# A change to a kernel

A Trainium2 kernel in raw Bass. Each change is traced through the code before it is run; then its result is given, and at the end why.

## The inputs

From the reference program:

~~~python
D_MODEL = 1024
BATCH = 1
SEQ = 1024
DEPTH = 1
DEC_BATCH = 8
DEC_SEQ = 4
PAST_LEN = 8192
PAGE_SIZE = 128
MIX_WIDTH = (3 * D_MODEL) // 2
GROUP_WIDTH = MIX_WIDTH // 3
RET_HEADS = 4
RET_DK = GROUP_WIDTH // RET_HEADS
RET_DV = GROUP_WIDTH // RET_HEADS
RET_CHUNK = 128
LRU_WIDTH = GROUP_WIDTH
LRU_BLOCKS = 8
LRU_BLOCK_W = LRU_WIDTH // LRU_BLOCKS
LRU_C = 8.0
CONV_W = 4
SWA_HEADS = 4
SWA_KV_HEADS = 2
SWA_GROUP = SWA_HEADS // SWA_KV_HEADS
SWA_HEAD_DIM = GROUP_WIDTH // SWA_HEADS
WINDOW = 128
NORM_EPS = 1e-6
NEG_INF = -1e30
SPLIT_SIZES = (RET_HEADS * RET_DK, RET_HEADS * RET_DK, RET_HEADS * RET_DV, RET_HEADS * RET_DV,
               LRU_WIDTH, LRU_WIDTH,
               SWA_HEADS * SWA_HEAD_DIM, SWA_KV_HEADS * SWA_HEAD_DIM, SWA_KV_HEADS * SWA_HEAD_DIM,
               SWA_HEADS * SWA_HEAD_DIM)
IN_WIDTH = sum(SPLIT_SIZES)
SPLIT_IDX = tuple(sum(SPLIT_SIZES[:i + 1]) for i in range(len(SPLIT_SIZES) - 1))
_drawn_inputs = setup_inputs
def setup_inputs(seed: int = 0) -> dict:
    key = jax.random.key(seed)
    ks = jax.random.split(key, 24)
    f32 = jnp.float32
    nrm = lambda k, shape: jax.random.normal(k, shape, dtype=f32)
    u = jax.random.uniform(ks[19], (DEPTH, LRU_WIDTH), dtype=f32, minval=0.9, maxval=0.999)
    p = jnp.power(u, 1.0 / LRU_C)
    lru_lambda = jnp.log(p) - jnp.log1p(-p)
    return {
        'x_prompt': nrm(ks[0], (BATCH, SEQ, D_MODEL)),
        'x_sample': nrm(ks[1], (DEC_BATCH, DEC_SEQ, D_MODEL)),
        'state_ret': 0.5 * nrm(ks[2], (DEPTH, DEC_BATCH, RET_HEADS, RET_DK, RET_DV)),
        'state_lru': 0.5 * nrm(ks[3], (DEPTH, DEC_BATCH, LRU_WIDTH)),
        'state_conv': nrm(ks[4], (DEPTH, DEC_BATCH, CONV_W - 1, LRU_WIDTH)),
        'cache_swa_k': nrm(ks[5], (DEPTH, DEC_BATCH, WINDOW, SWA_KV_HEADS, SWA_HEAD_DIM)),
        'cache_swa_v': nrm(ks[6], (DEPTH, DEC_BATCH, WINDOW, SWA_KV_HEADS, SWA_HEAD_DIM)),
        'norm_g': 1.0 + 0.02 * nrm(ks[7], (DEPTH, D_MODEL)),
        'w_in': nrm(ks[8], (DEPTH, D_MODEL, IN_WIDTH)) * D_MODEL ** -0.5,
        'w_out': nrm(ks[9], (DEPTH, MIX_WIDTH, D_MODEL)) * MIX_WIDTH ** -0.5,
        'ret_norm_g': 1.0 + 0.02 * nrm(ks[10], (DEPTH, RET_HEADS * RET_DV)),
        'conv_w': nrm(ks[11], (DEPTH, CONV_W, LRU_WIDTH)) * CONV_W ** -0.5,
        'conv_b': 0.02 * nrm(ks[12], (DEPTH, LRU_WIDTH)),
        'w_rgate': nrm(ks[13], (DEPTH, LRU_BLOCKS, LRU_BLOCK_W, LRU_BLOCK_W)) * LRU_BLOCK_W ** -0.5,
        'b_rgate': 0.02 * nrm(ks[14], (DEPTH, LRU_WIDTH)),
        'w_igate': nrm(ks[15], (DEPTH, LRU_BLOCKS, LRU_BLOCK_W, LRU_BLOCK_W)) * LRU_BLOCK_W ** -0.5,
        'b_igate': 0.02 * nrm(ks[16], (DEPTH, LRU_WIDTH)),
        'lru_lambda': lru_lambda,
        'q_norm_g': 1.0 + 0.02 * nrm(ks[17], (DEPTH, SWA_HEAD_DIM)),
        'k_norm_g': 1.0 + 0.02 * nrm(ks[18], (DEPTH, SWA_HEAD_DIM)),
        'attn_sinks': nrm(ks[20], (DEPTH, SWA_HEADS)),
    }
def setup_inputs(seed=0):
    import zlib
    import numpy as np
    out = dict(_drawn_inputs(seed))
    spreads = {}
    factors = {'ret_norm_g': 23.288,
     'b_rgate': 8.0,
     'b_igate': 7.087,
     'q_norm_g': 49.637,
     'k_norm_g': 9.03,
     'attn_sinks': 64.0}
    for name, (base, spread) in spreads.items():
        noise = np.random.default_rng([zlib.crc32(name.encode()), seed]).standard_normal(out[name].shape)
        drawn = base * np.exp(spread * noise) if base else spread * noise
        out[name] = __import__('jax').numpy.asarray(drawn.astype(out[name].dtype))
    for name, factor in factors.items():
        out[name] = (out[name] * factor).astype(out[name].dtype)
    return out
~~~

## The kernel

This version passes the check below. Parts that the changes do not touch are left out, as marked.

~~~python
from contextlib import ExitStack
import numpy as np
import concourse.bass as bass
from concourse import mybir
F32 = mybir.dt.float32
F32R = mybir.dt.float32r
ALU = mybir.AluOpType
ACT = mybir.ActivationFunctionType
AX = mybir.AxisListType
P = 128
D = 1024
SEQ = 1024
DB, DS = 8, 4
NS = DB * DS
TOK = SEQ + NS
NT = SEQ // P
KD = D // P
GW = 512
H = 4
DH = GW // H
KM = 3 * GW // P
W_IN = 9 * GW
PIECES = 4
UNIT = 256
NU = W_IN // UNIT
CH = TOK // 3
# ... lines 27 to 33 left out
UNITS = [("qk", 0), ("qk", 1), ("v", 0), ("v", 1), ("qk", 2), ("qk", 3), ("gB", 0), ("xb", 0),
# ... lines 35 to 46 stand in the diff
        return "kn_set" if kind == "kvC" else "qn_set", 9 * i + j + 1
    if kind == "gA":
        return "mix_g", 6 * i + j + 1
    if kind == "xb":
        return "xb_set", 6 * i + j + 1
    return "act_freed", sum(UNITS[v][0] not in ("kvC", "qC", "gA", "xb") for v, _ in GROUPS[:FIRST_GROUP[u] + j + 1])
K_ORDER = [*range(H, KM), *range(H)]
# ... lines 54 to 61 stand in the diff
N_CC = C_BIAS + 4 * P
def layer(nc, io):
    gammas = [float(1.0 - 2.0 ** (-5.0 - h)) for h in range(H)]
    with ExitStack() as ctx:
        def sb(name, shape, dt=F32, scope=ctx):
            return scope.enter_context(nc.sbuf_tensor(name, shape, dt))
# ... lines 68 to 70 left out
        h_hi = big[:, 0:KD * TOK].rearrange("p (k n) -> p k n", k=KD)
        h_lo = big[:, KD * TOK:2 * KD * TOK].rearrange("p (k n) -> p k n", k=KD)
        w_base = 2 * KD * TOK
        wsz = KD * UNIT
        def w_part(slot, part):
            a = w_base + (2 * slot + part) * wsz
            return big[:, a:a + wsz]
        def wo_part(i, part):
# ... lines 79 to 86 stand in the diff
        gain = sb("gain", [P, 2, DH])
# ... lines 88 to 92 left out
        junk = sb("junk", [P, UNIT])
# ... lines 94 to 98 left out
        xs = [flat[:, c * KD * CH:(c + 1) * KD * CH].rearrange("p (k n) -> p k n", k=KD) for c in range(3)]
# ... lines 100 to 102 left out
        with ExitStack() as r:
# ... lines 104 to 106 left out
            s0 = sb("s0", [P, DB, DH], scope=r)
# ... lines 108 to 114 left out
            S = sb("S", [P, 2, P], scope=r)
# ... lines 116 to 141 left out
            kn = sb("kn", [P, 2, DH], scope=r)
# ... lines 143 to 154 left out
        bb = [ctx.enter_context(nc.psum_tensor(f"branch{i}", [P, 512], F32)) for i in range(5)]
# ... lines 156 to 158 left out
        names = """par_in ident_in ident_32_in const_in cr_in wg_in cc_in raw_in s0_in kcache_in vcache_in
# ... lines 160 to 167 stand in the diff
            lru_set xb_set a2_set tails_turned tails_copied
# ... lines 169 to 174 left out
        S_ = {n: sem(n) for n in names}
        def stat_col(i, n=1):
            return stat[:, i:i + n]
        def proj_bank(g):
            return (pb[0], pb[1], pb[2], bb[0], pb[0], pb[1])[g] if g < 6 else pb[(g + 2) % 3]
# ... lines 180 to 192 left out
        def x_part(c, k0, k1):
            return io["x_T"][c][:, k0 * CH:k1 * CH].rearrange("p (k n) -> p k n", k=k1 - k0)
        @block.sync
        def _(sp):
            def store(dst, src, name):
# ... lines 198 to 207 stand in the diff
                    S_["vcache_in"], 16)
            def load_x(g):
                c, f = divmod(g, KD)
                sp.dma_start(x_res[:, g % 3, :], io["x_T"][c][:, f * CH:(f + 1) * CH]).then_inc(
# ... lines 212 to 221 stand in the diff
                        S_[f"x_in{4 * c + q}"], 16)
# ... lines 223 to 266 left out
            for half in range(2):
                if half:
                    sp.wait_ge(S_["biased"], 8)
# ... lines 270 to 275 stand in the diff
                    if t < NT:
# ... lines 277 to 279 left out
                    for b in range(DB):
                        rows = slice(b * DS, (b + 1) * DS)
# ... lines 282 to 289 stand in the diff
                if i >= 4:
                    sp.wait_ge(S_["w_hi_set"], PIECES * NU + i - 3)
# ... lines 292 to 307 left out
        RET_UNIT = {3: 0, 4: 1, 5: 2, 6: 3}
# ... lines 309 to 317 left out
        def att_slot(u, s):
# ... lines 319 to 325 left out
                return 1, s + 30
# ... lines 327 to 346 stand in the diff
                    pe.matmul(bb[1][:, 0:P], ones[:], ones[:], start=True, stop=True)
                for c in range(3):
                    banks = [proj_bank(2 * c), proj_bank(2 * c + 1)]
                    cols = slice(c * CH, (c + 1) * CH)
# ... lines 351 to 370 stand in the diff
                              start=True, stop=True).then_inc(S_["spread"], 1)
                pe.matmul(bb[0][:, 0:NS], ones[0:32, :], dgs[0:32, NT, :], start=True,
                          stop=True).then_inc(S_["spread"], 1)
            def group_half(u, j, half):
                g = FIRST_GROUP[u] + j
                bank = proj_bank(g)
                if half == 0:
                    if j == 0:
                        pe.wait_ge(S_["w_lo_set"], PIECES * (u + 1))
# ... lines 380 to 393 stand in the diff
                        mt, c = j // 3, j % 3
# ... lines 395 to 400 left out
            def ret_one(m):
# ... lines 402 to 406 left out
                    pe.wait_ge(S_["ident_in"], 16)
                if m > 0:
                    pe.wait_ge(S_["masked"], m)
                    pe.wait_ge(S_["kdec_set"], m)
                pe.matmul(bb[0][0:n, 0:n], qk[hd][:, 1, cols], qk[hd][:, 0, cols], start=True,
                          stop=True).then_inc(S_["scores_done"], 1)
                pe.transpose(bb[0][0:n, P:2 * P], qk[hd][:, 1, cols], ident[:]).then_inc(S_["kturn_done"], 1)
            def ret_two(m):
# ... lines 415 to 459 left out
            def ret_three(m):
                hd, c = divmod(m, 9)
                if c < NT:
# ... lines 463 to 468 stand in the diff
                    pe.wait_ge(S_["mix_a"], m)
                    pe.wait_ge(S_["ones_set"], 1)
# ... lines 471 to 486 left out
# ... lines 487 to 492 stand in the diff
            def turn_k(n9):
                t = n9 % 9
                n = tile_rows(t)
                pe.wait_ge(S_["kn_set"], n9 + 1)
                if n9 > 0:
                    pe.wait_ge(S_["kT_set"], n9)
                    if n9 >= 9:
                        pe.wait_ge(S_["qT_set"], 9)
                else:
                    pe.wait_ge(S_["gates_read"], 48)
                pe.transpose(bb[0][:, 0:n], kn[0:n, n9 % 2, :], ident[0:n, 0:n]).then_inc(S_["kT_done"], 1)
# ... lines 504 to 536 left out
            def att_values(half, t):
# ... lines 538 to 545 left out
                mm.then_inc(S_["av_done"], 1)
            def sample_q(half):
# ... lines 548 to 553 stand in the diff
                        pe.wait_ge(S_["tails_copied"], 1)
# ... lines 555 to 604 left out
            def side(u, s):
                if u in RET_UNIT and s < 12:
# ... lines 607 to 613 left out
                    if s < 9:
# ... lines 615 to 622 stand in the diff
                    lru_gates(LRU_AT["last"][u, s], (2,))
                if (u, s) == TAILS_AT:
# ... lines 625 to 634 stand in the diff
# ... lines 635 to 669 left out
        def _(act):
            def w_hi(u, piece):
                if u == 0:
                    act.wait_ge(S_[f"w0_in{piece}"], 16)
# ... lines 674 to 680 stand in the diff
                for p, (k0, _) in enumerate(FIRST_PIECES if c == 0 else ((0, 2), (2, 4), (4, 6), (6, 8))):
# ... lines 682 to 688 stand in the diff
                act.activation(x, x, ACT.Square, accum_out=row_ss[0:tile_rows(t), t:t + 1]).then_inc(S_["sq_set"], 1)
# ... lines 690 to 698 left out
            def gate_silu(r):
                act.wait_ge(S_["row_set"], r + 1)
                row = 4 + r
                act.activation(mixed[:, row, :], mixed[:, row, :], ACT.Silu).then_inc(S_["gate_set"], 1)
            def ga_gate(e):
# ... lines 704 to 723 stand in the diff
# ... lines 724 to 789 left out
            def lru_sqrt(f):
                act.wait_ge(S_["m2_set"], f + 1)
                act.activation(rgs[:, f % 2, :], tt[:], ACT.Sqrt, scale=0.25).then_inc(S_["m_set"], 1)
            def k_stat(u, j):
# ... lines 794 to 807 stand in the diff
                               scale=rcol[0:n, j:j + 1]).then_inc(S_["k_ss"], 1)
            def k_copy(n9):
                half, t = divmod(n9, 9)
                n = tile_rows(t)
                act.wait_ge(S_["kT_done"], n9 + 1)
                act.activation(kT[:, half, chunk_cols(t)], bb[0][:, 0:n], ACT.Copy).then_inc(S_["kT_set"], 1)
            def q_stat(u, j):
# ... lines 815 to 826 stand in the diff
# ... lines 827 to 879 left out
            def side(u, s):
                if s in w_at(u) and u + 1 < NU:
# ... lines 882 to 893 stand in the diff
# ... lines 894 to 913 left out
                if (u, s) in LRU_AT["decay"]:
# ... lines 915 to 924 stand in the diff
                    act.wait_ge(S_["tails_turned"], 1)
# ... lines 926 to 932 stand in the diff
                    act.wait_ge(S_["smix_c"], 2)
# ... lines 934 to 937 left out
                if c >= 2:
                    act.wait_ge(S_["y_done"], KD * (c - 1))
                rows = M_ROWS[piece]
# ... lines 941 to 953 stand in the diff
# ... lines 954 to 964 left out
# ... lines 965 to 972 stand in the diff
# ... lines 973 to 975 left out
# ... lines 976 to 981 stand in the diff
                for piece in range(2):
                    m_high(c, piece)
        @block.vector
        def _(dve):
# ... lines 986 to 990 left out
            def w_low(u, piece):
                dve.wait_ge(S_["w_hi_set"], PIECES * u + piece + 1)
                cols = w_cols(u, piece)
                dve.tensor_tensor(w_part(u % 2, 1)[:, cols], raw[:, cols], w_part(u % 2, 0)[:, cols].bitcast(F32),
                                  ALU.subtract).then_inc(S_["w_lo_set"], 1)
# ... lines 996 to 1002 stand in the diff
# ... lines 1003 to 1013 left out
                dve.tensor_scalar(ecol, ecol, EPS, None, ALU.mult).then_inc(S_["ecol_set"], 1)
# ... lines 1015 to 1023 left out
                dve.tensor_tensor(mixed[:, 4 + r, :], mixed[:, 4 + r, :], rb[:], ALU.mult).then_inc(S_["row_set"], 1)
            def xb_row(u, j):
# ... lines 1026 to 1028 left out
                if f == 0 and c == 0:
                    dve.wait_ge(S_["mix_a"], 36)
# ... lines 1031 to 1037 stand in the diff
                                      rb[:, SEQ:TOK].rearrange("p (b i) -> p b i", b=DB), ALU.mult)
                dve.tensor_tensor(xb[:, i, 3 + c * CH:3 + c * CH + n], bank[:, 0:n], rb[:, c * CH:c * CH + n],
# ... lines 1040 to 1046 stand in the diff
                cols = slice((j % 3) * CH, (j % 3 + 1) * CH)
                dve.tensor_tensor(bank[:, 0:CH], bank[:, 0:CH], rb[:, cols], ALU.mult).then_inc(S_["ga_set"], 1)
# ... lines 1049 to 1078 left out
            def ret_state(m):
                hd, c = divmod(m, 9)
                dve.wait_ge(S_["kv_done"], m + 1)
                dve.wait_ge(S_["o_done"], m + 1)
                if c == 0:
                    if hd >= 2:
                        dve.wait_ge(S_["stored_ret"], 32 * (hd - 1))
                    ins = dve.tensor_copy(S[:, hd % 2, :], bb[3][:, 0:DH])
                elif c < NT:
                    ins = dve.scalar_tensor_tensor(out=S[:, hd % 2, :], in0=S[:, hd % 2, :],
                                                   scalar=float(gammas[hd] ** P), in1=bb[3][:, 0:DH],
                                                   op0=ALU.mult, op1=ALU.add)
                else:
                    for g, bank in enumerate(state_banks(m)):
                        part = s0[:, 2 * g:2 * g + 2, :].rearrange("p b e -> p (b e)")
                        ins = dve.scalar_tensor_tensor(out=part, in0=part, scalar=float(gammas[hd] ** DS), in1=bank,
                                                       op0=ALU.mult, op1=ALU.add)
                ins.then_inc(S_["s_set"], 1)
            def ret_cross(m):
                dve.wait_ge(S_["cross_done"], m // 9 + 1)
                dve.tensor_copy(cross[:], bb[1 + m % 2][:, P:P + DH]).then_inc(S_["cross_set"], 1)
            def ret_mix(m):
                hd, c = divmod(m, 9)
                dve.wait_ge(S_["oT_done"], m + 1)
                g = par[:, PAR["ret_g"] + hd:PAR["ret_g"] + hd + 1]
                if c < NT:
                    dve.tensor_scalar(mixed[:, hd, chunk_cols(c)], bb[4][:, 0:P], g, None, ALU.mult).then_inc(
                        S_["mix_a"], 1)
                else:
                    link(dve.scalar_tensor_tensor(out=o_rs[:, 0, :], in0=bb[4][:, 0:NS], scalar=1.0 / DH,
                                                  in1=erow[:], op0=ALU.mult, op1=ALU.add))
                    dve.reciprocal(o_rs[:, 0, :], o_rs[:, 0, :]).then_inc(S_["o_ms"], 1)
                    dve.wait_ge(S_["o_set"], m + 1)
                    dve.wait_ge(S_["o_root"], hd + 1)
                    dve.scalar_tensor_tensor(out=mixed[:, hd, SEQ:TOK], in0=o_nrm[:, m % 2, 0:NS], scalar=g,
                                             in1=o_rs[:, 1, :], op0=ALU.mult, op1=ALU.mult).then_inc(
                                                 S_["mix_a"], 1)
# ... lines 1116 to 1131 left out
                link(dve.tensor_scalar(half_b[:], par[:, PAR["b_r"]:PAR["b_r"] + 2 * H], 0.5, None, ALU.mult))
# ... lines 1133 to 1179 left out
            def k_norm(u, j):
# ... lines 1181 to 1185 left out
                if n9 >= 2:
# ... lines 1187 to 1193 stand in the diff
                half = UNITS[u][1]
                n = tile_rows(j)
                g, n9 = FIRST_GROUP[u] + j, 9 * half + j
# ... lines 1197 to 1206 stand in the diff
            def wo_low(i):
# ... lines 1208 to 1283 left out
            def side(u, s):
                if s - 1 in w_at(u) and u + 1 < NU:
                    w_low(u + 1, w_at(u).index(s - 1))
                if u in RET_UNIT and s < 12:
# ... lines 1288 to 1290 left out
                    if 1 <= s < 9:
# ... lines 1292 to 1301 stand in the diff
                    scale_diagonals()
# ... lines 1303 to 1318 left out
                if (u, s) in LRU_AT["scan"]:
# ... lines 1320 to 1326 stand in the diff
                    x_lo(0, k)
            for c in range(1, 3):
                for k in range(KD):
# ... lines 1330 to 1343 stand in the diff
                        q_norm(u, j)
# ... lines 1345 to 1472 left out
    for half in range(2):
# ... lines 1474 to 1482 left out
def laid_out(x):
    f = {k: np.asarray(v) for k, v in x.items()}
    base = {"qk0": 0, "v": 1024, "gA": 1536, "xb": 2048, "gB": 2560, "qC": 3072, "kC": 3584, "vC": 3840, "gC": 4096}
    w = f["w_in"][0]
    units = []
    for kind, i in UNITS:
# ... lines 1489 to 1496 left out
    par = np.zeros((P, N_PAR), np.float32)
    def put(name, rows):
        par[:, PAR[name]:PAR[name] + rows.shape[0]] = rows.T
# ... lines 1500 to 1502 left out
    b_r, b_i = f["b_rgate"].reshape(H, P), f["b_igate"].reshape(H, P)
# ... lines 1504 to 1510 stand in the diff
            par[r, PAR["sink_s"] + half] = f["attn_sinks"][0, 2 * half + r // DS % 2]
    wg = np.zeros((P, H, P), np.float32)
    r_blocks, i_blocks = f["w_rgate"][0], f["w_igate"][0]
    for h in range(H):
        wg[:64, h] = np.concatenate([r_blocks[2 * h], i_blocks[2 * h]], axis=1)
# ... lines 1516 to 1526 stand in the diff
        "cache_kT": f["cache_swa_k"][0].transpose(2, 3, 0, 1).reshape(2, P, DB * WINDOW), "cache_v": f["cache_swa_v"][0], **constants(),
    }
OUTS = {"y_T": (3, KD, P, CH), "p_ret": (H, DH, DH), "p_lru": (1, GW), "p_conv": (3, GW),
# ... lines 1530 to 1539 left out
    io = {k: nc.dram_tensor(k, v.shape, F32, kind="ExternalInput").ap() for k, v in arrays.items()}
    for name, shape in OUTS.items():
        io[name] = nc.dram_tensor(f"out_{name}", shape, F32, kind="ExternalOutput").ap()
# ... lines 1543 to 1545 left out
    parts = [y[:SEQ], y[SEQ:], *(r[f"out_{name}"] for name in list(OUTS)[1:])]
    return tuple(np.ascontiguousarray(a).reshape(shape) for a, shape in zip(parts, SHAPES))
~~~

## The check

Each version is built for the chip and then run in the instruction-level simulator with its race detector on. The run must end, and the outputs must be finite and agree with the reference within bounds. A version can fail by a data race, a semaphore race, a deadlock, NaN or inf, wrong values, a read of memory that it has not written, or a refusal by the build. The simulator fills memory that was never written with NaN and refuses most reads of bytes that still belong to an earlier tile.

## Change 1, to the kernel above

~~~diff
--- before.py
+++ after.py
@@ -35,12 +35,14 @@
          ("xb", 1), ("gB", 1), ("gC", 0), ("gC", 1), ("kvC", 0), ("qC", 0), ("kvC", 1), ("qC", 1),
          ("gA", 0), ("gA", 1)]
 TOKEN_MAJOR = ("v", "kvC", "qC")
-FIRST_PIECES = ((0, 2), (2, 4), (4, 6), (6, 8))
+FIRST_PIECES = ((0, 1), (1, 3), (3, 5), (5, 8))
 def n_groups(u):
     return NT + 1 if UNITS[u][0] in TOKEN_MAJOR else 6
-FOLDS = [u for u in range(NU) if UNITS[u][0] in TOKEN_MAJOR]
+TOKEN_UNITS = [u for u in range(NU) if UNITS[u][0] in TOKEN_MAJOR]
 FIRST_GROUP = [sum(n_groups(v) for v in range(u)) for u in range(NU + 1)]
 GROUPS = [(u, j) for u in range(NU) for j in range(n_groups(u))]
+def done(g):
+    return sum(UNITS[u][0] not in TOKEN_MAJOR or j < NT for u, j in GROUPS[:g + 1])
 def freed(u, j):
     kind, i = UNITS[u]
     if kind in ("kvC", "qC"):
@@ -54,8 +56,8 @@
 M_ROWS = (slice(H, KM), slice(0, H))
 def m_count(c, piece):
     return 2 * c + piece + 1
-PAR = {"ret_g": 0, "conv_w": 4, "conv_b": 20, "b_r": 24, "b_i": 28, "lam": 32, "sink": 36, "sink_s": 40, "norm_g": 42}
-N_PAR = 50
+PAR = {"ret_g": 0, "conv_w": 4, "conv_b": 20, "b_r": 24, "b_i": 28, "lam": 32, "sink": 36, "sink_s": 40}
+N_PAR = 42
 C_MASK, C_QDEC, C_KDEC, C_MASKS, C_QDECS, C_VSEL, C_FOLD = 0, 512, 1024, 1028, 1156, 1284, 1292
 N_CR = 1324
 C_BIASS, C_BIAS = 0, 2 * AKEYS
@@ -79,8 +81,10 @@
             a = w_base + 2 * D * i if i < 2 else (i - 2) * 2 * D if i < KM - 2 else \
                 w_base + 2 * wsz + (i - KM + 2) * 2 * D
             return big[:, a + part * D:a + (part + 1) * D]
-        h_samp = sb("h_samp", [P, KD, 2 * NS], F32R)
-        raw = sb("raw", [P, wsz])
+        h_s = sb("h_s", [P, KD, NS])
+        hold = sb("hold", [P, UNIT])
+        lead = sb("lead", [P, KD + wsz])
+        ng, raw = lead[:, 0:KD], lead[:, KD:]
         ident = sb("ident", [P, P])
         ones = sb("ones", [P, P])
         par = sb("par", [P, N_PAR])
@@ -160,8 +164,8 @@
             w0_in0 w0_in1 w0_in2 w0_in3 x_in0 x_in1 x_in2 x_in3 x_in4 x_in5 x_in6 x_in7 x_in8 x_in9 x_in10 x_in11
             xt_in0 xt_in1 xt_in2 xt_in3 xt_in4 xt_in5 xt_in6 xt_in7 xt_in8 x_again0 x_again1 x_again2 wo_in0 wo_in1 wo_in2 wo_in3
             stored_cache stored_ret stored_tails stored_kv stored_y0 stored_y1 stored_y2
-            ones_set h_hi_set h_lo_set hs_set v_part sq_set e9_set rcol_set ecol_set diag_set spread rb_set
-            row_set gate_set ga_set ga_silu w_hi_set w_lo_set proj_done act_freed fold_set folded
+            ones_set h_hi_set h_lo_set hs_set v_part pre_done held hold_part sq_set e9_set rcol_set ecol_set diag_set spread rb_set
+            row_set gate_set ga_set ga_silu w_hi_set w_lo_set proj_done act_freed
             scores_done kturn_done masked kdec_set qdec_set vsel_set o_done kv_done s_set cross_done cross_set
             o_ss o_pow o_ms o_root o_set oT_done mix_a
             lam_exp decay_set conv_set gates_done gates_read exp_set m2_set m_set
@@ -198,10 +202,11 @@
                 sp.dma_start(dst, src).then_inc(S_[name], 16)
                 n_stores[name] = n_stores.get(name, 0) + 16
             def load_w(u):
-                if u > 0:
-                    sp.wait_ge(S_["w_hi_set"], PIECES * u)
-                    sp.wait_ge(S_["w_lo_set"], PIECES * u)
-                sp.dma_start(raw[:], io["w_units"][u]).then_inc(S_["raw_in"], 16)
+                sp.wait_ge(S_["w_hi_set"], PIECES * u)
+                sp.wait_ge(S_["w_lo_set"], PIECES * u)
+                if u - 1 in TOKEN_UNITS:
+                    sp.wait_ge(S_["pre_done"], TOKEN_UNITS.index(u - 1) + 1)
+                sp.dma_start(raw[:], io["w_units"][u - 1]).then_inc(S_["raw_in"], 16)
             def load_cache(half):
                 sp.dma_start(kcT[:].rearrange("p b w -> p (b w)"), io["cache_kT"][half]).then_inc(S_["kcache_in"], 16)
                 sp.dma_start(cache[:], io["cache_v"][:, :, half].rearrange("b w d -> w b d")).then_inc(
@@ -212,10 +217,14 @@
                     S_[f"x_again{g % 3}"], 16)
             for p, (k0, k1) in enumerate(FIRST_PIECES):
                 cols = slice(k0 * UNIT, k1 * UNIT)
-                sp.dma_start(raw[:, cols], io["w_units"][0][:, cols]).then_inc(S_[f"w0_in{p}"], 16)
                 if p == 0:
-                    sp.dma_start(par[:], io["params"]).then_inc(S_["par_in"], 16)
-                sp.dma_start(xs[0][:, k0:k1, :], x_part(0, k0, k1)).then_inc(S_[f"x_in{p}"], 16)
+                    sp.dma_start(lead[:, 0:KD + k1 * UNIT], io["w_first0"]).then_inc(S_["w0_in0"], 16)
+                else:
+                    sp.dma_start(raw[:, cols], io[f"w_first{p}"]).then_inc(S_[f"w0_in{p}"], 16)
+                if p > 1:
+                    sp.dma_start(xs[0][:, k0:k1, :].rearrange("p k n -> p (k n)"), io[f"x_first{p}"]).then_inc(
+                        S_[f"x_in{p}"], 16)
+            sp.dma_start(par[:], io["params"]).then_inc(S_["par_in"], 16)
             for c in range(1, 3):
                 for q in range(4):
                     sp.dma_start(xs[c][:, 2 * q:2 * q + 2, :], x_part(c, 2 * q, 2 * q + 2)).then_inc(
@@ -270,6 +279,7 @@
                     sp.dma_start(cc[:, C_BIAS:N_CC], io["c_att"][:, N_CC:N_CC + 4 * P]).then_inc(S_["cc_in"], 16)
                     sp.wait_ge(S_["sav_done"], 1)
                     load_cache(1)
+                    load_w(16)
                 for t in (NT - 1, NT):
                     n9 = 9 * half + t
                     sp.wait_ge(S_["kn_set"], n9 + 1)
@@ -282,8 +292,6 @@
                         store(io["s_k"][b, WINDOW - DS:WINDOW, half], kn[rows, n9 % 2, :], "stored_kv")
                         store(io["s_v"][b, WINDOW - DS:WINDOW, half], v_c[rows, half, t, :], "stored_kv")
                 load_w(15 + 2 * half)
-                if half == 0:
-                    load_w(16)
             sp.wait_ge(S_["w_hi_set"], PIECES * NU)
             sp.wait_ge(S_["w_lo_set"], PIECES * NU)
             for i, k in enumerate(K_ORDER):
@@ -327,20 +335,34 @@
             return None
         def state_banks(m):
             return bb[0][:, UNIT:], bb[3][:, 0:UNIT], bb[4][:, UNIT:], bb[2 - m % 2][:, UNIT:]
-        WARM = 11
+        WARM = 8
         @block.tensor
         def _(pe):
             def three_pass(out, a_hi, a_lo, b_hi, b_lo, first, last):
                 pe.matmul(out, a_lo, b_hi, start=first, stop=False)
                 pe.matmul(out, a_hi, b_lo, start=False, stop=False)
                 return pe.matmul(out, a_hi, b_hi, start=False, stop=last)
-            def sample_pass(out, a, b_hi, b_lo, first, last):
-                if first:
-                    pe.matmul(out[0:2 * NS, :], a, b_hi, start=True, stop=False)
-                mm = pe.matmul(out[0:NS, :], a[:, 0:NS], b_lo, start=False, stop=False)
-                if not first:
-                    mm = pe.matmul(out[0:2 * NS, :], a, b_hi, start=False, stop=last)
-                return mm
+            def sample_rows(u):
+                i = TOKEN_UNITS.index(u)
+                pe.wait_ge(S_["raw_in"], 16 * u)
+                if i == 0:
+                    pe.wait_ge(S_["hs_set"], 1)
+                else:
+                    pe.wait_ge(S_["held"], i)
+                if i == 1:
+                    pe.wait_ge(S_["rb_set"], 5)
+                if i == 2:
+                    pe.wait_ge(S_["gates_read"], 48)
+                if i == 3:
+                    pe.wait_ge(S_["tails_copied"], 1)
+                if i == 5:
+                    pe.wait_ge(S_["smix_c"], 1)
+                for k in range(KD):
+                    for g in range(4):
+                        mm = pe.matmul(bb[4][32 * g:32 * g + NS, 0:64], h_s[:, k, :],
+                                       raw[:, k * UNIT + 64 * g:k * UNIT + 64 * g + 64], start=(k == 0),
+                                       stop=(k == KD - 1))
+                mm.then_inc(S_["pre_done"], 1)
             def first_unit():
                 pe.wait_ge(S_["ones_set"], 1)
                 for _ in range(WARM):
@@ -351,20 +373,28 @@
                     if c == 2:
                         pe.wait_ge(S_["act_freed"], 2)
                     for k in range(KD):
+                        parts = [[w_part(0, i)[:, k * UNIT + mt * P:k * UNIT + (mt + 1) * P] for i in range(2)]
+                                 for mt in range(2)]
                         pe.wait_ge(S_["h_hi_set"], KD * c + k + 1)
-                        pe.wait_ge(S_["h_lo_set"], KD * c + k + 1)
                         for p, (k0, _) in enumerate(FIRST_PIECES):
                             if c == 0 and k == k0:
                                 pe.wait_ge(S_["w_hi_set"], p + 1)
+                        for mt in range(2):
+                            pe.matmul(banks[mt][:, 0:CH], parts[mt][0], h_hi[:, k, cols], start=(k == 0), stop=False)
+                        for p, (k0, _) in enumerate(FIRST_PIECES):
+                            if c == 0 and k == k0:
                                 pe.wait_ge(S_["w_lo_set"], p + 1)
                         for mt in range(2):
-                            w = [w_part(0, i)[:, k * UNIT + mt * P:k * UNIT + (mt + 1) * P] for i in range(2)]
-                            mm = three_pass(banks[mt][:, 0:CH], w[0], w[1], h_hi[:, k, cols], h_lo[:, k, cols],
-                                            k == 0, k == KD - 1)
+                            pe.matmul(banks[mt][:, 0:CH], parts[mt][1], h_hi[:, k, cols], start=False, stop=False)
+                        pe.wait_ge(S_["h_lo_set"], KD * c + k + 1)
+                        for mt in range(2):
+                            mm = pe.matmul(banks[mt][:, 0:CH], parts[mt][0], h_lo[:, k, cols], start=False,
+                                           stop=(k == KD - 1))
                             if k == KD - 1:
                                 mm.then_inc(S_["proj_done"], 1)
             def spread_scale():
                 pe.wait_ge(S_["diag_set"], 1)
+                pe.wait_ge(S_["held"], 1)
                 for r in range(4):
                     rows = slice(32 * r, 32 * r + 32)
                     pe.matmul(bb[1 + r][:, 0:32 * NT], ones[rows, :], dgs[rows, 0:NT, :].rearrange("p t n -> p (t n)"),
@@ -380,14 +410,15 @@
                         pe.wait_ge(S_["w_hi_set"], PIECES * (u + 1))
                     name, n = freed(*GROUPS[g - 3])
                     pe.wait_ge(S_[name], n)
+                if UNITS[u][0] in TOKEN_MAJOR and j == NT:
+                    if u + 1 in TOKEN_UNITS and half == 1:
+                        sample_rows(u + 1)
+                    return
                 for k in range(4 * half, 4 * half + 4):
                     if UNITS[u][0] in TOKEN_MAJOR:
                         n = tile_rows(j)
                         cols = chunk_cols(j)
                         w = [w_part(u % 2, i)[:, k * UNIT:(k + 1) * UNIT] for i in range(2)]
-                        if j == NT:
-                            mm = sample_pass(bank[:, 0:UNIT], h_samp[:, k, :], w[0], w[1], k == 0, k == KD - 1)
-                            continue
                         mm = three_pass(bank[0:n, 0:UNIT], h_hi[:, k, cols], h_lo[:, k, cols], w[0], w[1],
                                         k == 0, k == KD - 1)
                     else:
@@ -463,6 +494,8 @@
                     pe.wait_ge(S_["o_set"], m + 1)
                     if m > 0:
                         pe.wait_ge(S_["mix_a"], m)
+                    if m == 0:
+                        pe.wait_ge(S_["held"], 2)
                     pe.transpose(bb[4][:, 0:P], o_nrm[:, m % 2, :], ident[:]).then_inc(S_["oT_done"], 1)
                 else:
                     pe.wait_ge(S_["o_ss"], m + 1)
@@ -487,6 +520,7 @@
             def turn_tails():
                 pe.wait_ge(S_["lru_set"], H)
                 pe.wait_ge(S_["gates_read"], 48)
+                pe.wait_ge(S_["held"], 3)
                 for f in range(H):
                     mm = pe.transpose(bb[4][0:36, f * P:(f + 1) * P], tails[:, f, :], ident[:])
                 mm.then_inc(S_["tails_turned"], 1)
@@ -548,6 +582,7 @@
                 return qT[:, (9 * half + NT) % 2, 0:2 * NS].rearrange("p (g b i) -> p b g i", g=2, b=DB)
             def samp_scores(half, part):
                 if part == 0:
+                    pe.wait_ge(S_["held"], 5 + half)
                     pe.wait_ge(S_["qT_set"], 9 * half + 9)
                     pe.wait_ge(S_["kcache_in"], 16 * (half + 1))
                     if half == 0:
@@ -615,8 +650,8 @@
                         ret_one(base + s)
                 if (u, s) == (2, 3):
                     spread_scale()
-                if (u, s) == (2, 15):
-                    pe.wait_ge(S_["hs_set"], 2)
+                if (u, s) in ((1, 11), (11, 11)):
+                    sample_rows(u + 1)
                 if (u, s) in LRU_AT["gates"]:
                     lru_gates(LRU_AT["gates"][u, s], (0, 1))
                 if (u, s) in LRU_AT["last"]:
@@ -625,10 +660,10 @@
                     turn_tails()
                 if att_slot(u, s):
                     att_side(*att_slot(u, s))
-                if UNITS[u][0] == "kvC" and s % 2 == 1 and s >= 3:
+                if UNITS[u][0] == "kvC" and s % 2 == 1 and 3 <= s < 17:
                     turn_k(9 * UNITS[u][1] + (s - 3) // 2)
-                if UNITS[u][0] == "qC" and s == 1:
-                    turn_k(9 * UNITS[u][1] + NT)
+                if UNITS[u][0] == "qC" and s < 2:
+                    turn_k(9 * UNITS[u][1] + NT - 1 + s)
             first_unit()
             for u in range(1, NU):
                 for j in range(n_groups(u)):
@@ -674,7 +709,7 @@
                 else:
                     act.wait_ge(S_["raw_in"], 16 * u)
                 if u >= 2:
-                    act.wait_ge(S_["proj_done"], FIRST_GROUP[u - 1])
+                    act.wait_ge(S_["proj_done"], done(FIRST_GROUP[u - 1] - 1))
                 cols = w_cols(u, piece)
                 act.activation(w_part(u % 2, 0)[:, cols], raw[:, cols], ACT.Copy).then_inc(S_["w_hi_set"], 1)
             def x_hi(c, k):
@@ -682,7 +717,7 @@
                     if k == k0:
                         act.wait_ge(S_[f"x_in{4 * c + p}"], 16)
                 act.activation(h_hi[:, k, c * CH:(c + 1) * CH], xs[c][:, k, :], ACT.Copy,
-                               scale=par[:, PAR["norm_g"] + k:PAR["norm_g"] + k + 1]).then_inc(S_["h_hi_set"], 1)
+                               scale=ng[:, k:k + 1]).then_inc(S_["h_hi_set"], 1)
             def x_square(t):
                 act.wait_ge(S_[f"xt_in{t}"], 16)
                 x = x_tok[t][0:tile_rows(t), :]
@@ -704,20 +739,28 @@
                 act.wait_ge(S_["ga_set"], e + 1)
                 bank = proj_bank(FIRST_GROUP[16] + e)
                 act.activation(bank[:, 0:CH], bank[:, 0:CH], ACT.Silu).then_inc(S_["ga_silu"], 1)
-            def fold_copy(u):
-                g, f = FIRST_GROUP[u] + NT, FOLDS.index(u)
-                act.wait_ge(S_["proj_done"], g + 1)
-                if UNITS[u][0] == "kvC":
-                    act.wait_ge(S_["k_ss"], 2 * (9 * UNITS[u][1] + NT))
-                if UNITS[u][0] == "qC":
-                    act.wait_ge(S_["q_ss"], 2 * (9 * UNITS[u][1] + NT))
-                act.activation(junk[0:NS, :], proj_bank(g)[NS:2 * NS, 0:UNIT], ACT.Copy).then_inc(S_["fold_set"], 1)
-                act.wait_ge(S_["folded"], f + 1)
+            def hold_copy(u):
+                i = TOKEN_UNITS.index(u)
+                act.wait_ge(S_["pre_done"], i + 1)
+                if i > 0:
+                    before, half = TOKEN_UNITS[i - 1], UNITS[TOKEN_UNITS[i - 1]][1]
+                    if UNITS[before][0] == "v":
+                        act.wait_ge(S_["act_freed"], freed(before, NT)[1])
+                    else:
+                        act.wait_ge(S_["kn_set" if UNITS[before][0] == "kvC" else "qn_set"], 9 * half + 9)
+                for g in range(4):
+                    ins = act.activation(hold[0:NS, 64 * g:64 * g + 64], bb[4][32 * g:32 * g + NS, 0:64], ACT.Copy)
+                    ins.then_inc(S_["held" if g == 3 else "hold_part"], 1)
+            def rows_of(u, j):
+                return hold if j == NT else proj_bank(FIRST_GROUP[u] + j)
             def evacuate(u, j):
                 kind, i = UNITS[u]
                 g = FIRST_GROUP[u] + j
-                act.wait_ge(S_["proj_done"], g + 1)
+                act.wait_ge(S_["proj_done"], done(g))
                 bank = proj_bank(g)
+                if kind == "v" and j == NT:
+                    bank = hold
+                    act.wait_ge(S_["held"], TOKEN_UNITS.index(u) + 1)
                 mt, c = (j % 2, j // 2) if u == 0 else (j // 3, j % 3)
                 cols = slice(c * CH, (c + 1) * CH)
                 if kind == "v":
@@ -794,14 +837,16 @@
                 half = UNITS[u][1]
                 n = tile_rows(j)
                 g, n9 = FIRST_GROUP[u] + j, 9 * half + j
-                act.wait_ge(S_["proj_done"], g + 1)
+                act.wait_ge(S_["proj_done"], done(g))
                 if u == 12 and j == 0:
                     act.wait_ge(S_["lru_set"], H)
                 if n9 > 0:
                     act.wait_ge(S_["k_ss"], 2 * n9)
                 if half == 1:
                     act.wait_ge(S_["q_ss"], 2 * (NT + 1))
-                bank = proj_bank(g)
+                if j == NT:
+                    act.wait_ge(S_["held"], TOKEN_UNITS.index(u) + 1)
+                bank = rows_of(u, j)
                 act.activation(junk[0:n, 0:DH], bank[0:n, 0:DH], ACT.Square,
                                accum_out=stat[0:n, 12 + n9 % 2:13 + n9 % 2]).then_inc(S_["k_ss"], 1)
                 act.activation(v_c[0:n, half, j, :], bank[0:n, DH:2 * DH], ACT.Copy,
@@ -815,12 +860,14 @@
                 half = UNITS[u][1]
                 n = tile_rows(j)
                 g, n9 = FIRST_GROUP[u] + j, 9 * half + j
-                act.wait_ge(S_["proj_done"], g + 1)
+                act.wait_ge(S_["proj_done"], done(g))
                 act.wait_ge(S_["k_ss"], 2 * (NT + 1) * (half + 1))
                 if n9 > 0:
                     act.wait_ge(S_["q_ss"], 2 * n9)
+                if j == NT:
+                    act.wait_ge(S_["held"], TOKEN_UNITS.index(u) + 1)
                 for i in range(2):
-                    act.activation(junk[0:n, i * DH:(i + 1) * DH], proj_bank(g)[0:n, i * DH:(i + 1) * DH], ACT.Square,
+                    act.activation(junk[0:n, i * DH:(i + 1) * DH], rows_of(u, j)[0:n, i * DH:(i + 1) * DH], ACT.Square,
                                    accum_out=stat[0:n, 20 + 2 * (n9 % 2) + i:21 + 2 * (n9 % 2) + i]).then_inc(
                                        S_["q_ss"], 1)
             def q_copy(n9):
@@ -882,12 +929,6 @@
                     w_hi(u + 1, w_at(u).index(s))
                 if u == 1 and s <= NT:
                     x_square(s)
-                if (u, s) == (2, 8):
-                    act.wait_ge(S_["h_lo_set"], 3 * KD)
-                    act.activation(h_samp[:, :, 0:NS], h_hi[:, :, SEQ:TOK].bitcast(F32), ACT.Copy).then_inc(
-                        S_["hs_set"], 1)
-                    act.activation(h_samp[:, :, NS:], h_lo[:, :, SEQ:TOK].bitcast(F32), ACT.Copy).then_inc(
-                        S_["hs_set"], 1)
                 if (u, s) == (2, 4):
                     spread_copy()
                 if (u, s) == (2, 6):
@@ -915,10 +956,10 @@
                     lru_decay(LRU_AT["decay"][u, s])
                 if (u, s) in LRU_AT["sqrt"]:
                     lru_sqrt(LRU_AT["sqrt"][u, s])
-                if UNITS[u][0] == "kvC" and s % 2 == 1 and s >= 3:
+                if UNITS[u][0] == "kvC" and s % 2 == 1 and 3 <= s < 17:
                     k_copy(9 * UNITS[u][1] + (s - 3) // 2)
-                if UNITS[u][0] == "qC" and s == 1:
-                    k_copy(9 * UNITS[u][1] + NT)
+                if UNITS[u][0] == "qC" and s < 2:
+                    k_copy(9 * UNITS[u][1] + NT - 1 + s)
                 if att_slot(u, s):
                     att_side(*att_slot(u, s))
                 if (u, s) == (TAILS_AT[0], TAILS_AT[1] + 1):
@@ -926,7 +967,7 @@
                     act.activation(tail_rows[:], bb[4][0:36, :], ACT.Copy).then_inc(S_["tails_copied"], 1)
             def wo_high(i):
                 act.wait_ge(S_[f"wo_in{i % 4}"], 16 * (i // 4 + 1))
-                act.wait_ge(S_["proj_done"], FIRST_GROUP[NU - 1 if i < 2 else NU])
+                act.wait_ge(S_["proj_done"], done(FIRST_GROUP[NU - 1 if i < 2 else NU] - 1))
                 act.activation(wo_part(i, 0), wo_raw[i % 4], ACT.Copy).then_inc(S_["w_hi_set"], 1)
             def m_high(c, piece):
                 if c == 0 and piece == 0:
@@ -941,13 +982,16 @@
                 act.activation(m_hi[:, c % 2, rows, :], mixed[:, rows, c * CH:(c + 1) * CH], ACT.Copy).then_inc(
                     S_["m_hi_set"], 1)
             def lam_exp():
+                act.wait_ge(S_["par_in"], 16)
                 act.activation(sp_t[:, 0, :], par[:, PAR["lam"]:PAR["lam"] + H], ACT.Abs).then_inc(
                     S_["chain_a"], 1)
                 act.wait_ge(S_["chain_a"], 1)
                 act.activation(sp_t[:, 1, :], sp_t[:, 0, :], ACT.Exp, scale=-1.0).then_inc(S_["lam_exp"], 1)
+            for p in range(2):
+                act.dma_start(xs[0][:, FIRST_PIECES[p][0]:FIRST_PIECES[p][1], :].rearrange("p k n -> p (k n)"),
+                              io[f"x_first{p}"]).then_inc(S_[f"x_in{p}"], 16)
             act.wait_ge(S_["ones_set"], 1)
             act.activation(junk[:, 0:1], ones[:, 0:1], ACT.Copy)
-            act.wait_ge(S_["par_in"], 16)
             for p, (k0, k1) in enumerate(FIRST_PIECES):
                 w_hi(0, p)
                 for k in range(k0, k1):
@@ -965,8 +1009,6 @@
             for u in range(1, NU):
                 for j in range(n_groups(u)):
                     side(u, 2 * j)
-                    if j == NT:
-                        fold_copy(u)
                     if UNITS[u][0] == "kvC":
                         k_stat(u, j)
                     elif UNITS[u][0] == "qC":
@@ -976,6 +1018,8 @@
                     elif UNITS[u][0] != "xb":
                         evacuate(u, j)
                     side(u, 2 * j + 1)
+                    if j == n_groups(u) - 1 and u + 1 in TOKEN_UNITS:
+                        hold_copy(u + 1)
             for i in range(2, KM):
                 wo_high(i)
             for c in range(1, 3):
@@ -996,7 +1040,7 @@
             def x_lo(c, k):
                 dve.wait_ge(S_["h_hi_set"], KD * c + k + 1)
                 dve.scalar_tensor_tensor(out=h_lo[:, k, c * CH:(c + 1) * CH], in0=xs[c][:, k, :],
-                                         scalar=par[:, PAR["norm_g"] + k:PAR["norm_g"] + k + 1],
+                                         scalar=ng[:, k:k + 1],
                                          in1=h_hi[:, k, c * CH:(c + 1) * CH].bitcast(F32), op0=ALU.mult,
                                          op1=ALU.subtract).then_inc(S_["h_lo_set"], 1)
             def token_scale():
@@ -1031,7 +1075,7 @@
                     dve.wait_ge(S_["stored_ret"], 32 * H)
                 if f < 2 and c == 0:
                     dve.memset(xb[:, i, 0:3], 0.0)
-                dve.wait_ge(S_["proj_done"], g + 1)
+                dve.wait_ge(S_["proj_done"], done(g))
                 if c == 2:
                     dve.tensor_tensor(xb[:, i, 3 + SEQ:].rearrange("p (b i) -> p b i", b=DB)[:, :, 3:7],
                                       bank[:, n:CH].rearrange("p (b i) -> p b i", b=DB),
@@ -1040,7 +1084,7 @@
                                   ALU.mult).then_inc(S_["xb_set"], 1)
             def ga_row(u, j):
                 g = FIRST_GROUP[u] + j
-                dve.wait_ge(S_["proj_done"], g + 1)
+                dve.wait_ge(S_["proj_done"], done(g))
                 if (u, j) == (16, 0):
                     dve.wait_ge(S_["rb_set"], 5)
                 bank = proj_bank(g)
@@ -1187,7 +1231,10 @@
                     dve.wait_ge(S_["kT_done"], n9 - 1)
                 if n9 == 9:
                     dve.wait_ge(S_["stored_kv"], 16 * (2 + 2 * DB))
-                dve.scalar_tensor_tensor(out=kn[0:n, n9 % 2, :], in0=proj_bank(g)[0:n, 0:DH],
+                if j == NT:
+                    dve.wait_ge(S_["held"], TOKEN_UNITS.index(u) + 1)
+                bank = hold if j == NT else proj_bank(g)
+                dve.scalar_tensor_tensor(out=kn[0:n, n9 % 2, :], in0=bank[0:n, 0:DH],
                                          scalar=stat[0:n, 16 + n9 % 2:17 + n9 % 2], in1=gain[0:n, 1, :],
                                          op0=ALU.mult, op1=ALU.mult).then_inc(S_["kn_set"], 1)
             def q_norm(u, j):
@@ -1197,10 +1244,13 @@
                 dve.wait_ge(S_["q_pow"], n9 + 1)
                 if n9 >= 2:
                     dve.wait_ge(S_["qT_done"], n9 - 1)
+                if j == NT:
+                    dve.wait_ge(S_["held"], TOKEN_UNITS.index(u) + 1)
+                bank = hold if j == NT else proj_bank(g)
                 for i in range(2):
                     c = 24 + 2 * (n9 % 2) + i
                     ins = dve.scalar_tensor_tensor(out=qn[0:n, n9 % 2, i * DH:(i + 1) * DH],
-                                                   in0=proj_bank(g)[0:n, i * DH:(i + 1) * DH],
+                                                   in0=bank[0:n, i * DH:(i + 1) * DH],
                                                    scalar=stat[0:n, c:c + 1], in1=gain[0:n, 0, :],
                                                    op0=ALU.mult, op1=ALU.mult)
                     ins.then_inc(S_["qn_set" if i else "qn_half"], 1)
@@ -1292,10 +1342,10 @@
                         ret_state(base + s - 1)
                     if s == 9:
                         ret_cross(base + NT)
+                    if s >= 3:
+                        ret_mix(base + s - 3)
                     if s == 10:
                         ret_state(base + NT)
-                    if s >= 3:
-                        ret_mix(base + s - 3)
                 if (u, s) == (1, 10):
                     token_scale()
                 if (u, s) == (2, 1):
@@ -1320,7 +1370,6 @@
                     lru_scan(LRU_AT["scan"][u, s])
                 if att_slot(u, s):
                     att_side(*att_slot(u, s))
-            dve.wait_ge(S_["par_in"], 16)
             for p, (k0, k1) in enumerate(FIRST_PIECES):
                 w_low(0, p)
                 for k in range(k0, k1):
@@ -1330,14 +1379,12 @@
                     x_lo(c, k)
             for p in range(PIECES):
                 w_low(1, p)
+            dve.wait_ge(S_["h_lo_set"], 3 * KD)
+            dve.tensor_tensor(h_s[:], h_hi[:, :, SEQ:TOK].bitcast(F32), h_lo[:, :, SEQ:TOK].bitcast(F32),
+                              ALU.add).then_inc(S_["hs_set"], 1)
             for u in range(1, NU):
                 for j in range(n_groups(u)):
                     side(u, 2 * j)
-                    if j == NT:
-                        bank = proj_bank(FIRST_GROUP[u] + j)
-                        dve.wait_ge(S_["fold_set"], FOLDS.index(u) + 1)
-                        dve.tensor_tensor(bank[0:NS, 0:UNIT], bank[0:NS, 0:UNIT], junk[0:NS, :],
-                                          ALU.add).then_inc(S_["folded"], 1)
                     if UNITS[u][0] == "kvC":
                         k_norm(u, j)
                     if UNITS[u][0] == "qC":
@@ -1504,7 +1551,6 @@
     put("b_r", np.concatenate([b_r[:, :64], b_i[:, :64]], axis=1))
     put("b_i", np.concatenate([b_i[:, 64:], b_r[:, 64:]], axis=1))
     put("lam", f["lru_lambda"].reshape(H, P))
-    put("norm_g", f["norm_g"].reshape(KD, P))
     par[:, PAR["sink"]:PAR["sink"] + H] = f["attn_sinks"]
     for half in range(2):
         for r in range(2 * NS):
@@ -1516,11 +1562,18 @@
         wg[64:, h] = np.concatenate([i_blocks[2 * h + 1], r_blocks[2 * h + 1]], axis=1)
     x = np.concatenate([f["x_prompt"].reshape(SEQ, D), f["x_sample"].reshape(NS, D)])
     state = np.concatenate([f["state_conv"].reshape(DB * 3, GW), f["state_lru"].reshape(DB, GW)])
+    x_T = x.reshape(3, CH, KD, P).transpose(0, 3, 2, 1).reshape(3, P, KD * CH)
+    first = {}
+    for p, (k0, k1) in enumerate(FIRST_PIECES):
+        piece = units[0][:, k0 * UNIT:k1 * UNIT]
+        first[f"w_first{p}"] = np.concatenate([f["norm_g"].reshape(KD, P).T, piece], axis=1) if p == 0 else piece
+        first[f"x_first{p}"] = x_T[0][:, k0 * CH:k1 * CH]
     return {
+        **first,
         "x_prompt": f["x_prompt"].reshape(SEQ, D), "x_sample": f["x_sample"].reshape(NS, D),
-        "x_T": x.reshape(3, CH, KD, P).transpose(0, 3, 2, 1).reshape(3, P, KD * CH),
+        "x_T": x_T,
         "state_T": state.reshape(NS, H, P).transpose(2, 1, 0).reshape(P, H * NS),
-        "w_units": np.stack(units), "w_out": f["w_out"][0], "params": par,
+        "w_units": np.stack(units[1:]), "w_out": f["w_out"][0], "params": par,
         "qk_gain": np.concatenate([f["q_norm_g"][0], f["k_norm_g"][0]]),
         "w_gates": wg.reshape(P, H * P), "state_ret": f["state_ret"][0],
         "cache_k": f["cache_swa_k"][0],
~~~

### Trace

1. The hunks, in order.
- `FIRST_PIECES` becomes uneven; `done(g)` recounts `proj_done` without the `j == NT` groups; `norm_g` leaves `par`.
- New `h_s`, `hold`, `lead` (`ng` plus `raw`); new semaphores `pre_done`, `held`, `hold_part`.
- SP: `load_w` waits on `pre_done` and reads `w_units[u - 1]`; `par` loads later; `load_w(16)` moves.
- PE: `sample_rows` writes `bb[4]`; `first_unit` is split into three passes; `held` waits go before other `bb[4]` writers; `group_half` returns early; `turn_k` slots move.
- ACT: `hold_copy` replaces `fold_copy`; readers use `hold`; two x DMAs; the `par_in` wait moves into `lam_exp`.
- DVE: `ng`, `done(g)`, `hold`; `ret_mix` now precedes `ret_state(base + NT)`; the `par_in` wait and the fold go; `h_s` is built.
- Host: `w_first*`, `x_first*`, `units[1:]`.

2. Counts. `TOKEN_UNITS` = [2, 3, 12, 13, 14, 15]. `FIRST_GROUP` begins 0, 6, 12, 21, 30. `done(12)` = 13, `done(19)` = 20, `done(20)` = 20, `done(21)` = 21. PE returns at g = 20 without an increment, so these match. `w_hi(4)` waits `done(20)` = 20, all matmuls through unit 2, the last readers of slot 0. `wo_high` waits `done(125)` = 126 − 6 = 120, the final total. Unseen users of `proj_done` are left out.

3. First loads. `w_first0` is [128, 8 + 256] and `lead[:, 0:KD + k1 * UNIT]` has 264 columns. `x_hi(0, 0)` follows `w_hi(0, 0)`, which waits `w0_in0`; `x_lo` waits `h_hi_set`, so `ng` is landed for both. Later loads write only `raw`. `x_in0`, `x_in1` come from ACT's queue, `x_in2`, `x_in3` from SP, one DMA each. `w_cols` is left out. In `first_unit` the two groups sit in different banks and each opens with `start=(k == 0)`. `w_units[u - 1]` agrees with `units[1:]`.

4. `sample_rows` operands. `h_s[:, k, :]` is [128, 32] fp32, the `raw` slice [128, 64] fp32, the output 32 partitions at 0, 32, 64, 96. The Trainium skill, TensorE: Matmul & The Clock Gate, allows column positions at those four starts. Can one `start=True` spoil a neighbour? The Trainium skill, PSUM — Partial Sum Buffer, says the clear covers the bank only on the quadrants written, and that groups in different quadrants are independent. `h_s` is written after `h_lo_set` 24 and read after `hs_set` 1. `hold_copy` puts quadrant g at columns 64g, the original column order.

5. `raw` reuse. `sample_rows(2)` waits `raw_in` 32; `load_w(3)` waits `pre_done` 1. Middle: `load_w(14)` waits 4. Last: `load_w(16)` waits 6, raised by `sample_rows(15)`. Each overwrite follows the read.

6. `hold` and `bb[4]` hand-over. `sample_rows` i waits `held` i. `hold_copy(3)` waits `act_freed` of group (2, 8); `hold_copy(13)` waits `kn_set` 9, `hold_copy(14)` `qn_set` 9, `hold_copy(15)` `kn_set` 18. These are the same values `freed` returns. `spread_scale` (r = 3 is `bb[4]`) waits `held` 1 and i = 1 waits `rb_set` 5; `ret_three(0)` waits `held` 2; `turn_tails` 3; `samp_scores` 5 and 6. The removed fold took `fold_set`, `folded` and `hs_set` 2 with it on all three engines; its `k_ss`/`q_ss` waits guarded only its own `junk` write.

7. Cycles. `k_norm(12, 8)` waits `kT_done` 7; `turn_k` runs n9 = 0..6 at s = 3..15, giving 7. n9 = 7, 8 run at (13, 0), (13, 1), mirrored by `k_copy`. `load_w(16)` now stands behind the `cc` load and `load_cache(1)`, so its `pre_done` 6 wait cannot hold them. `gates_read` 48 at (11, 11), `tails_copied` by the end of unit 12 and `smix_c` 1 by the end of unit 14 depend on `LRU_AT`, `TAILS_AT` and `att_slot`, which are left out. No cycle shows in the printed lines.

8. `par`. DVE reads it in `ret_mix` and for `half_b` with no own wait now. Order can come through ACT after `lam_exp`; that call site is left out.

9. The DVE swap, head 0, base = 0, s = 10. Before: `ret_state(8)`, then `ret_mix(7)`. After: `ret_mix(7)`, then `ret_state(8)`.
- `ret_state(8)` waits `kv_done` 9, then reads `state_banks(8)`: `bb[0][:, UNIT:]`, `bb[3][:, 0:UNIT]`, `bb[4][:, UNIT:]`, `bb[2][:, UNIT:]`, all 128 partitions.
- `ret_mix(7)` waits only `oT_done` 8, reads `bb[4][:, 0:P]`, and raises `mix_a` to 8.
- PE writes `bb[4][:, UNIT:]` before `kv_done` 9. Formerly `ret_mix(7)` sat behind the `kv_done` 9 wait. Is its read still ordered with that write? One DVE wait left ahead in printed code is `cross_done` in `ret_cross` at s = 9, and whether that covers the state matmuls is in lines left out. A PE wait on `mix_a` 8 ahead of those matmuls cannot exist: under the former order it would have been a cycle.

10. The other side of the swap. The sample branch of `ret_three(8)` waits `o_ss` 9, `mix_a` 8, `ones_set` 1, and produces `bb[4][:, 0:NS]`, which `ret_mix(8)` reads. The DVE queue is strict FIFO per the same PSUM page, so `mix_a` 8 formerly came after `ret_state(8)`'s reads of `bb[4][:, UNIT:]`. Now `mix_a` 8 fires just before those four reads begin, releasing PE to write bank `bb[4]` while DVE reads it. The same release carried `ret_one(9)`, whose printed waits are `masked` 9 and `kdec_set` 9 and which writes `bb[0][:, 0:2P]` against the read of `bb[0][:, UNIT:]`. The bytes are disjoint, but that page warns that a different address in the same bank and quadrant still collides. The diff adds no `s_set` wait on PE; lines 471 to 486 and part of `ret_one` are left out. The pattern repeats at m = 17, 26, 35.

11. Weighing. The new sample path closes on operands, counts, `raw`, `hold` and its own `bb[4]` uses. Cycles in step 7 and the `par` order in step 8 hang on unseen tables and show no fault in print. The swap removes two orders that the printed code supplied, one ahead of `ret_mix(7)` and one behind `ret_state(8)`, and nothing in the diff replaces them. It is met in unit 3, before any of the waits of units 11 to 15. The forecast is a PSUM bank race on `bb[4]` between PE and DVE at the end of head 0, with a pass still possible if the unprinted retention lines already carry those waits.

Verdict before the run: it fails with a data race (chance of passing: 36 in 100).

### Result

The version failed with a data race.

~~~text
PsumBankConflict: PSUM bank conflict (core 0): DVE READ(branch4) and the earlier PE WRITE(branch4) both use PSUM bank 7, partitions 0-31, and nothing orders them: the earlier instruction is PE instruction #751 and engine DVE is only synchronized with PE instructions through #746.
Prior Instruction I-1271 :  PE Matmult out=[dt.float32@branch4_set+256:[[512, 128], [1, 256]]] in=[dt.float32@v_sel_set+16384:[[256, 32], [1, 256]], dt.float32@k_dec_set+16384:[[256, 32], [1, 128]]] start_tensor_calc=True stop_tensor_calc=True tile_size=(32, 128) tile_position=(64, 0) 
Current Instruction I-7258 : DVE TensorScalarPtr wait:S[oT_done]>=8 out=[dt.float32@mixed_set+896:[[12672, 128], [1, 128]]] in=[dt.float32@branch4_set:[[512, 128], [1, 128]], dt.float32@par_set:[[42, 128], [1, 1]]] op0=AluOpType.mult reverse0=False op1=AluOpType.bypass reverse1=False apply_transpose=False is_tensor_scalar_addr=False is_scalar_tensor_tensor=False is_tensor_tensor_scan=False negate_second_output=False  update:S[mix_a]++1
~~~

## Trying a fix

Step 9 found it: the write at `branch4_set+256` is `bb[4][:, UNIT:]`; the read storing to `mixed_set+896`, with `oT_done` 8, is `ret_mix(7)`. The swap took the `kv_done` 9 wait from its front. Restoring the order supplies that wait and mends m = 16, 25 and 34 too.

~~~diff
--- before.py
+++ after.py
@@ -1343,8 +1343,8 @@
                     if s == 9:
                         ret_cross(base + NT)
+                    if s == 10:
+                        ret_state(base + NT)
                     if s >= 3:
                         ret_mix(base + s - 3)
-                    if s == 10:
-                        ret_state(base + NT)
                 if (u, s) == (1, 10):
                     token_scale()
~~~

`ret_state(8)` again waits `kv_done` 9 before `ret_mix(7)` reads `bb[4]`, and `mix_a` 8 again follows its state reads. The order is that of the passing version, and the new `held` waits ahead of `ret_three(0)` need nothing from these calls, so no cycle is added. The remaining risk is a second fault hidden behind the first, in the attention uses of `bb[4]` or the unseen `par` order. Chance of passing: 84 in 100.

The patched version passed the check.

The pass confirms that the restored order closes the reported fault; the patched version was not run on a chip. The patch gives up only the swap hunk of the change. Where `kv_done` 9 is raised stands in `ret_two_more`, whose lines are left out; the pass shows only that the `kv_done` 9 and `o_done` 9 waits of `ret_state(8)` together cover the reported write. If `kv_done` 9 alone covers it, a wait for it placed before `ret_mix(7)` would keep the swap and mend this read, but not the earlier `mix_a` 8 of step 10; this was not run.

## Why change 1 failed

The rule comes from the Trainium skill, PSUM — Partial Sum Buffer: two engines collide on one bank and quadrant even at different columns. A chip is harmed where the two overlap in time: status 1004 and mostly wrong reads (not run). Before the change, `ret_state(8)` came first in the DVE queue, and its `kv_done` 9 and `o_done` 9 waits protected the read.

The trace in hindsight. Step 9 decided it. The message settles its doubt: the `cross_done` wait does not cover the state matmul. Step 2 is partly false: "`wo_high` waits `done(125)`" holds for i ≥ 2; for i < 2 it waits `done(119)` = 114. Step 10 rested on left-out lines for the write to `bb[4][:, 0:NS]` and the place of `ret_one(9)`; the patched version restores the order there, but no run shows these accesses failing. Steps 7 and 8 rested on left-out tables and call sites; the patched version leaves those lines as they were and passes, so they close in the simulator. Step 11 did not rank step 9 above step 10.

To carry over. When two calls on one engine swap places in a raw Bass kernel, list the waits that the call moved forward used to inherit and the increments that now fire earlier. Test each against every other engine's access to the same PSUM bank and quadrant, whatever the columns, and in SBUF to the same bytes where either side writes.
